# A change to a kernel

A Trainium2 kernel in raw Bass. Each change is traced through the code before it is run; then its result is given, and at the end why.

## The inputs

From the reference program:

~~~python
D_MODEL = 1024
BATCH = 1
SEQ = 256
DEPTH = 1
PLE_DIM = 256
CONV_WIDTH = D_MODEL // 2
CONV_HEADS = 8
CONV_K = 3
SGU_WIDTH = D_MODEL // 2
SGU_HEADS = 8
SGU_HEAD_DIM = SGU_WIDTH // SGU_HEADS
CHUNK = 128
MIX_WIDTH = CONV_WIDTH + SGU_WIDTH
IN_PROJ_WIDTH = 3 * CONV_WIDTH + 2 * SGU_WIDTH
N_GROUPS = 4
EXPERTS_PER_GROUP = 8
TOP_K_INNER = 2
D_EXPERT = D_MODEL // 2
EPS = 1e-6
CHUNK_2 = 64
CONV_DIM = D_MODEL // 2
CONV_WIDTH_2 = 31
N_HEADS = 8
HEAD_DIM = 64
ATT_DIM = N_HEADS * HEAD_DIM
QBLOCK = 128
D_FF = ((8 * D_MODEL + 3 * 256 - 1) // (3 * 256)) * 256
IN_COLS = 2 * CONV_DIM + 3 * ATT_DIM + 2 * D_MODEL
_drawn_inputs = setup_inputs
def setup_inputs(seed=0):
    out = dict(first_inputs(seed))
    for name, value in second_inputs(seed + 1).items():
        if name != "x":
            out[name + "_2"] = value
    return out
def setup_inputs(seed=0):
    import zlib
    import numpy as np
    out = dict(_drawn_inputs(seed))
    spreads = {}
    factors = {'b_group': 2.791,
     'b_router': 3.754,
     'g_ple': 6.17,
     'conv_ln_b_2': 5.093,
     'b_conv_branch_2': 2.992}
    for name, (base, spread) in spreads.items():
        noise = np.random.default_rng([zlib.crc32(name.encode()), seed]).standard_normal(out[name].shape)
        drawn = base * np.exp(spread * noise) if base else spread * noise
        out[name] = __import__('jax').numpy.asarray(drawn.astype(out[name].dtype))
    for name, factor in factors.items():
        out[name] = (out[name] * factor).astype(out[name].dtype)
    return out
~~~

## The kernel

This version passes the check below. Parts that the changes do not touch are left out, as marked.

~~~python
from contextlib import ExitStack
import numpy as np
import concourse.bass as bass
from concourse import mybir
F32 = mybir.dt.float32
R32 = mybir.dt.float32r
I32 = mybir.dt.int32
ALU = mybir.AluOpType
ACT = mybir.ActivationFunctionType
AX = mybir.AxisListType.X
M, ADD, SUB, MAX = ALU.mult, ALU.add, ALU.subtract, ALU.max
T = 256
D = 1024
# ... lines 14 to 27 stand in the diff
               ("pre2", 8), ("dw_w", 124), ("dw_b", 4), ("ln_g", 4), ("ln_b", 4), ("b_cb", 8), ("post2", 8),
               ("fpre2", 8)):
    VEC[_n] = _at
    _at += _w
N_VEC = _at
def moe_order():
    return [(k, 2 * q + r) for q in range(NP) for k in "gud" for r in range(2)]
# ... lines 35 to 42 left out
class Sig:
    def __init__(self, sem, keys, base=0):
        self.sem, self.keys, self.base, self.done = sem, list(keys), base, 0
        self.n = {k: base + i + 1 for i, k in enumerate(self.keys)}
        self.earlier = None
        assert len(self.n) == len(self.keys)
    def then(self, keys):
        later = Sig(self.sem, keys, self.base + len(self.keys))
        later.earlier = self
        return later
    def at(self, *key):
        return self.sem, self.n[key if len(key) != 1 else key[0]]
    def up(self, *key):
        key = key if len(key) != 1 else key[0]
        assert self.earlier is None or self.earlier.done == len(self.earlier.keys), (key, self.earlier.keys)
        assert self.done < len(self.keys) and self.keys[self.done] == key, (key, self.keys[self.done:self.done + 1])
        self.done += 1
        return self.sem, 1
class Chain:
    def __init__(self, sem):
        self.sem, self.n = sem, 0
    def up(self):
        self.n += 1
        return self.sem, 1
    def at(self):
        return self.sem, self.n
def build(nc, dr, out_ap):
    ctx = ExitStack()
    with ctx:
        def sem(name):
            return ctx.enter_context(nc.semaphore(name))
        def sig(name, keys):
            return Sig(sem(name), keys)
        ring = ctx.enter_context(nc.sbuf_tensor("ring", [128, RING, SLOT], F32))
        ring_at = nc.sbuf_base - 4 * RING * SLOT
# ... lines 78 to 83 stand in the diff
        NAR = 22528
        arena = ctx.enter_context(nc.sbuf_tensor("arena", [128, NAR], F32))
        arena_at = nc.sbuf_base - 4 * NAR
        ps = [ctx.enter_context(nc.psum_tensor(f"ps{i}", [128, 512], F32)) for i in range(8)]
        def A(at, *shape):
            n = 1
            for s in shape:
                n *= s
            assert at + n <= NAR, (at, n)
            v = arena[:, at:at + n]
            if len(shape) == 2:
                v = v.rearrange("p (a b) -> p a b", a=shape[0])
            elif len(shape) == 3:
                v = v.rearrange("p (a b c) -> p a b c", a=shape[0], b=shape[1])
            return v
        def rounded(name, at, *shape):
            return nc.alloc_sbuf_tensor_at(name, [128, *shape], R32, offset=arena_at + 4 * at)
        ident = cst[:, C_ID:C_ID + 128]
        U = cst[:, C_U:C_U + 128]
        tri = cst[:, C_TRI:C_TRI + 128]
# ... lines 104 to 109 stand in the diff
        order = stream()
        index = {k: i for i, k in enumerate(order)}
        moe_at = {k: i for i, k in enumerate(moe_order())}
        ring_sem = [sem(f"ring{i}") for i in range(10)]
        s_half = sem("half")
# ... lines 115 to 123 left out
        def slot(*key):
            return view(place[index[key]][0])
        def loaded(*key):
            k, n = place[index[key]]
            return ring_sem[k], 16 * n
# ... lines 129 to 173 left out
        gu = sig("gu", [(q, k) for q in range(NP) for k in "gu"])
# ... lines 175 to 185 left out
        def split_hi(e, n):
            for i in range(split_to["act"], min(n, len(pieces))):
# ... lines 188 to 190 left out
                elif j == 0:
                    e.wait_ge(*loaded(name, m))
# ... lines 193 to 197 left out
                e.activation(wh(i), raw_piece(i), ACT.Copy).then_inc(*hi.up(i))
            split_to["act"] = max(split_to["act"], min(n, len(pieces)))
        def split_lo(e, n):
            for i in range(split_to["dve"], min(n, len(pieces))):
                e.wait_ge(*hi.at(i))
                e.tensor_tensor(wl(i), raw_piece(i), wh(i), SUB).then_inc(*lo.up(i))
            split_to["dve"] = max(split_to["dve"], min(n, len(pieces)))
        def mm(e, o, l, r, first, final):
            return e.matmul(o, l, r, start=first, stop=final, skip_group_check=True)
        def three(e, out, name, n, j, xh, xl, ready=None, cn=8, sub=None):
# ... lines 208 to 218 left out
            k.then_inc(*proj.up(name, n, j if sub is None else 2 * j + sub))
# ... lines 220 to 236 left out
        def mean(e, out, src, w, ready, key):
            n = len(ready)
            for c in range(n):
                e.wait_ge(*ready[c])
                k = mm(e, out, w, src[:, c, :], c == 0, c == n - 1)
            k.then_inc(*means.up(key))
        means = sig("means", ["r1", "r3", "r4", "r5", "mu", "var", "r6", "r7"])
        roots = sig("roots", ["r1", "rt", "vv", "r2", "r3", "r4", "r45", "rs", "r6", "r7", "o0", "o1"])
        recips = sig("recips", ["r1", "rt", "vv", "r2", "r3", "r4", "r45", "rs", "r6", "r7", "o0", "o1"])
        def root(e, key, dst, src):
            e.activation(dst, src, ACT.Sqrt, bias=eps[:, 0:1]).then_inc(*roots.up(key))
# ... lines 248 to 261 stand in the diff
        Z = A(o + 2048, 4, 258)
        CR = A(o + 3080, 4, 256)
# ... lines 264 to 270 stand in the diff
        MIXH, MIXL = rounded("mix_h", 6144, 8, 256), rounded("mix_l", 4096, 8, 256)
        LB = SM[:, 0:36]
        RT, VS, VM, VV, R2 = (SM[:, x:x + 2] for x in (40, 42, 44, 46, 48))
        R2P = SM[:, 704:708].rearrange("p (n i) -> p n i", n=2)
        wsv = WS[:, 0:4, :].rearrange("p a (h t) -> p (a h) t", h=2)
# ... lines 276 to 279 left out
        u_ = sig("u", range(4))
# ... lines 281 to 284 left out
        cgate = sig("cgate", range(4))
        zx = sig("zx", range(4))
        conv = sig("conv", range(4))
        sgu = sig("sgu", range(4))
        mixed = sig("mixed", range(4))
        mix_h = xg_h.then([4, 5, 6, 7, 0, 1, 2, 3])
        bgate = sig("bgate", range(4))
        mix = xg.then([4, 5, 6, 7, 0, 1, 2, 3])
        wrg = sig("wrg", range(8))
        x1 = sig("x1", [(0, 0), (0, 1), (1, 0), (1, 1)])
        turned = sig("turned", range(4))
# ... lines 296 to 301 stand in the diff
        def mixer_pe(e):
            for j in range(4):
                three(e, ps[3 + j][:, 0:256], "in1", 0, j, XGH, XGL, xg if j == 0 else None)
# ... lines 305 to 316 left out
            for j in range(4):
                e.wait_ge(*u_.at(j))
# ... lines 319 to 321 left out
            for j in range(4):
                b = 3 + j
                e.wait_ge(*zx.at(j))
# ... lines 325 to 329 left out
                k.then_inc(*sgu.up(j))
            for j in range(4):
                e.wait_ge(*cgate.at(j))
                three(e, ps[CB[j]][:, 0:256], "in1", 4, j, XGH, XGL)
        def out1_pe(e):
# ... lines 335 to 337 left out
            def turn(n):
                e.wait_ge(*x1.at(n, 1))
                for q in (2 * n, 2 * n + 1):
                    e.wait_ge(*mixed.at(q))
                    for cc in range(2):
                        for i in range(2):
                            k = e.transpose(ps[3 + q][:, (cc * 2 + i) * 128:(cc * 2 + i) * 128 + 128],
                                            XK[:, i, (2 * q + cc) * 128:(2 * q + cc) * 128 + 128], ident)
                    k.then_inc(*turned.up(q))
# ... lines 347 to 363 left out
        def mixer_dve(e):
# ... lines 365 to 400 left out
            for j in range(4):
                e.wait_ge(*proj.at("in1", 2, j))
                e.tensor_tensor(CR[:, j, :], ps[CB[j]][:, 0:256], R2B, M).then_inc(*cgate.up(j))
                split_lo(e, j + 15)
            for j in range(4):
                z = Z[:, j, 2:258]
                e.wait_ge(*proj.at("in1", 3, j))
                e.wait_ge(*cgate.at(j))
                e.tensor_tensor(z, ps[3 + j][:, 0:256], CR[:, j, :], M).then_inc(*zx.up(j))
                e.wait_ge(*zx.at(j))
                e.tensor_scalar(CR[:, j, :], z, vcol("w_conv", 8 + j), None, M).then_inc(*vc.up())
                for k in (1, 0):
                    e.wait_ge(*vc.at())
                    e.scalar_tensor_tensor(out=CR[:, j, :], in0=Z[:, j, k:k + 256], scalar=vcol("w_conv", 4 * k + j),
                                           in1=CR[:, j, :], op0=M, op1=ADD).then_inc(*vc.up())
                e.wait_ge(*vc.at())
                e.tensor_tensor(CR[:, j, :], CR[:, j, :], R1B, M).then_inc(*conv.up(j))
                split_lo(e, j + 19)
            e.wait_ge(l_bb, 32)
            for j in range(4):
                mj = Z[:, j, 2:258]
                mx = mj.rearrange("p (i t) -> p i t", i=2)
                e.wait_ge(*sgu.at(j))
                e.wait_ge(*conv.at(j))
                e.scalar_tensor_tensor(out=mx[:, 0, :], in0=ps[3 + j][:, 0:128], scalar=vcol("g_sgu", j),
                                       in1=BB[:, j, :], op0=M, op1=ADD).then_inc(*vc.up())
                e.scalar_tensor_tensor(out=mx[:, 1, :], in0=ps[3 + j][:, 128:256], scalar=vcol("g_sgu", j),
                                       in1=BB[:, j, :], op0=M, op1=ADD).then_inc(*vc.up())
# ... lines 429 to 431 left out
            for j in range(4):
                e.wait_ge(*mix_h.at(4 + j))
                e.tensor_tensor(MIXL[:, 4 + j, :], Z[:, j, 2:258], MIXH[:, 4 + j, :], SUB).then_inc(*mix.up(4 + j))
            for j in range(4):
# ... lines 436 to 438 left out
                e.tensor_tensor(MIXL[:, j, :], CR[:, j, :], MIXH[:, j, :], SUB).then_inc(*mix.up(j))
# ... lines 440 to 443 left out
        def out1_dve(e):
            e.wait_ge(l_wr, 16)
            for c in range(8):
                e.tensor_scalar(wr[:, c, :], wr[:, c, :], vcol("g_ffn", c), None, M).then_inc(*wrg.up(c))
            def part(n, i):
                x = XK[:, i, n * 512:n * 512 + 512]
                e.wait_ge(*proj.at("out1", n, i))
                e.tensor_tensor(x, x, ps[CB[2 * n + i]][:, :], ADD).then_inc(*x1.up(n, i))
            def copied(q):
                e.wait_ge(*turned.at(q))
# ... lines 454 to 456 left out
            part(0, 0)
            part(0, 1)
            part(1, 0)
# ... lines 460 to 465 stand in the diff
        r2sum = sig("r2sum", [0])
        def mixer_act(e):
            e.preload_act_table_set("sqrt_and_others")
            e.wait_ge(l_xT, 16)
            e.wait_ge(l_vec, 16)
            for c in range(8):
                e.activation(XGH[:, c, :], XT[:, c, :], ACT.Copy, scale=vcol("g_mix", c)).then_inc(*xg_h.up(c))
# ... lines 473 to 478 left out
            for i in range(2):
                if i:
                    e.wait_ge(*ac.at())
                e.activation(VG.rearrange("p a b -> p (a b)"), XK[:, i, :], ACT.Square, scale=1.0 / 32,
                             accum_out=RT[:, i:i + 1]).then_inc(*ac.up())
            e.wait_ge(*ac.at())
            root(e, "rt", RT, RT)
            for j in range(4):
                e.wait_ge(*u_.at(j))
                e.activation(UG[:, j, :], UG[:, j, :], ACT.Gelu_apprx_tanh).then_inc(*gelu_u.up(j))
            split_hi(e, 12)
            e.wait_ge(*recips.at("rt"))
# ... lines 491 to 502 left out
            for j in range(4):
                e.wait_ge(*mixed.at(j))
                e.activation(MIXH[:, 4 + j, :], Z[:, j, 2:258], ACT.Copy).then_inc(*mix_h.up(4 + j))
            for j in range(4):
                e.wait_ge(*bgate.at(j))
                e.activation(MIXH[:, j, :], CR[:, j, :], ACT.Copy).then_inc(*mix_h.up(j))
                split_hi(e, j + 23)
        def out1_act(e):
            def copied(q):
                e.wait_ge(*turned.at(q))
                e.activation(XT[:, 2 * q:2 * q + 2, :].rearrange("p a b -> p (a b)"), ps[3 + q][:, :],
                             ACT.Copy).then_inc(*xT1_a.up(q))
            def squares(n):
                for i in range(2):
                    e.wait_ge(*x1.at(n, i))
                    if n or i:
                        e.wait_ge(*s2.at(n, 0) if i else s2.at(n - 1, 1))
                    e.activation(CR[:, 0:2, :].rearrange("p a b -> p (a b)"), XK[:, i, n * 512:n * 512 + 512],
                                 ACT.Square, scale=1.0 / 32, accum_out=R2P[:, n, i:i + 1]).then_inc(*s2.up(n, i))
            split_hi(e, FIRST)
# ... lines 523 to 528 stand in the diff
            root(e, "r2", R2, R2)
        def mixer_pool(e):
# ... lines 531 to 536 left out
        at = [50]
        def small(n):
            v = SM[:, at[0]:at[0] + n]
            at[0] += n
            assert at[0] <= 704
            return v
# ... lines 543 to 550 left out
        v1, oh1, e1min = small(2), two(8), small(2)
        e2 = two(8)
        v2, oh2, e2min = small(2), two(8), small(2)
        dv, ex = small(2), small(2)
        inb = two(8)
        mask = small(64).rearrange("p (i g e) -> p i g e", i=2, g=4)
        mk = mask.rearrange("p i g e -> p i (g e)")
        pos = two(32)
        cm = small(1)
# ... lines 560 to 571 stand in the diff
        logit = sig("logit", range(2))
        def route_pe(e):
            e.wait_ge(*masked.at(0))
            mm(e, ps[3][:, 0:32], U, mk[:, 0, :], True, True)
            mm(e, ps[3][:, 32:64], U, mk[:, 1, :], True, False)
            mm(e, ps[3][:, 32:64], one, mk[:, 0, :], False, True)
            mm(e, ps[3][:, 64:96], one, mk[:, 0, :], True, False)
            mm(e, ps[3][:, 64:96], one, mk[:, 1, :], False, True).then_inc(*counted.up(0))
        def route_act(e):
            e.preload_act_table_set("exp_and_others")
            e.wait_ge(*gmax.at("neg"))
# ... lines 583 to 593 stand in the diff
                e.tensor_reduce(mx, src, AX, ALU.max).then_inc(*vc.up())
                e.wait_ge(*vc.at())
                e.tensor_tensor(eq, src, mx.unsqueeze(2).to_broadcast([128, 2, n]), ALU.is_equal).then_inc(*vc.up())
# ... lines 597 to 601 left out
                e.tensor_tensor(eq, i8, mn.unsqueeze(2).to_broadcast([128, 2, n]), ALU.is_equal).then_inc(*vc.up())
            e.wait_ge(*lg.at(0))
            e.wait_ge(l_lb, 16)
            e.wait_ge(*recips.at("r2"))
            for i in range(2):
                e.scalar_tensor_tensor(out=LG[:, i, :], in0=ps[3 + i][:, 0:36], scalar=R2[:, i:i + 1], in1=LB, op0=M,
                                       op1=ADD).then_inc(*logit.up(i))
            e.wait_ge(l_cst, 16)
            e.wait_ge(*logit.at(1))
# ... lines 611 to 617 left out
            for i in range(2):
                e.tensor_reduce(es[:, i, :], em[:, i].rearrange("p g e -> p e g"), AX, ADD).then_inc(*vc.up())
# ... lines 620 to 622 left out
            e.scalar_tensor_tensor(out=e2, in0=oh1, scalar=-1e30, in1=es, op0=M, op1=ADD).then_inc(*vc.up())
            e.wait_ge(*vc.at())
            first_max(e2, 8, v2, oh2, e2min)
            e.tensor_tensor(dv, v2, v1, SUB).then_inc(*gap.up(0))
            e.wait_ge(*vc.at())
            e.tensor_tensor(inb, oh1, oh2, ADD).then_inc(*vc.up())
            e.wait_ge(*vc.at())
            for i in range(2):
# ... lines 631 to 636 stand in the diff
                                   op0=ADD, op1=M).then_inc(*vc.up())
            e.wait_ge(*vc.at())
            e.tensor_scalar(pos, pos, -1.0, None, ADD).then_inc(*slots.up(0))
            e.tensor_reduce(cm, ps[3][:, 64:96], AX, ALU.max).then_inc(*vc.up())
            e.wait_ge(*vc.at())
            e.tensor_scalar(flag[:], cm, float(CAP), None, ALU.is_gt).then_inc(*flagged.up(0))
        def combine_dve(e):
            e.wait_ge(*egap.at(0))
            e.tensor_scalar(den, ex, 1.0, None, ADD).then_inc(*vc.up())
# ... lines 646 to 656 left out
            for i in range(2):
                e.scalar_tensor_tensor(out=inn[:, i, :], in0=oh2[:, i, :], scalar=w2[:, i:i + 1], in1=inn[:, i, :],
                                       op0=M, op1=ADD).then_inc(*vc.up())
            e.wait_ge(*vc.at())
            for i in range(2):
# ... lines 662 to 752 stand in the diff
                    for f in range(4):
                        for r in range(2):
# ... lines 755 to 783 stand in the diff
                    for y in range(2):
                        for c in range(2):
                            k = mm(e, ps[PB[h]][:, y * 256:y * 256 + 256],
# ... lines 787 to 838 stand in the diff
                        e.wait_ge(*acc.at(q - 1, z))
# ... lines 840 to 869 stand in the diff
                        e.wait_ge(*ppm.at(h))
# ... lines 871 to 893 stand in the diff
        WD = A(6144 + 1024, 4, 128)
# ... lines 895 to 901 stand in the diff
        ov_gu = sig("ov_gu", [(x, j, z) for x in range(NE) for j in range(4) for z in range(2)])
        ov_s = sig("ov_s", [(x, j) for x in range(NE) for j in range(4)])
        ov_h = sig("ov_h", [(x, j, k) for x in range(NE) for j in range(4) for k in range(2)])
        ov_d = sig("ov_d", [(x, j) for x in range(NE) for j in range(8)])
        ov_y = sig("ov_y", [(x, j) for x in range(NE) for j in range(8)])
        def over(e, body):
            e.wait_ge(*flagged.at(0))
            e.wait_ge(*acc.at(NP - 1, 3))
            v = e.value_load(flag[0:1, 0:1], min_val=0, max_val=1)
            with e.If(v > 0):
# ... lines 912 to 922 stand in the diff
                k = e.transpose(ps[0][0:32, i * 128:i * 128 + 128], CO[:, i, :], ident)
            k.then_inc(*ov_x.up("co"))
            e.wait_ge(*ov_in.at("co"))
            for x in range(NE):
                if x:
                    e.wait_ge(*ov_h.at(x - 1, 3, 1))
                mm(e, ps[1][:, 0:256], ident[0:32, x:x + 1].to_broadcast([32, 128]), COT[0:32, :], True,
                   True).then_inc(*ov_b.up(x))
                for j in range(4):
                    if j:
                        e.wait_ge(*ov_h.at(x, j - 1, 1))
                    for z, key in enumerate("gu"):
                        e.wait_ge(ov_l[key], 16 * (4 * x + j + 1))
# ... lines 936 to 939 left out
                for j in range(8):
# ... lines 941 to 943 left out
                    elif x:
                        e.wait_ge(*ov_y.at(x - 1, 7))
                    for f in range(4):
# ... lines 947 to 952 stand in the diff
            e.tensor_scalar(CO, pos, float(CAP) - 0.5, None, ALU.is_ge).then_inc(*ov_in.up("cut"))
            e.wait_ge(*ov_in.at("cut"))
            e.tensor_tensor(CO, CO, cb, M).then_inc(*ov_in.up("kept"))
            e.wait_ge(*ov_x.at("co"))
            e.tensor_copy(COT[0:32, :], ps[0][0:32, 0:256]).then_inc(*ov_in.up("co"))
            for x in range(NE):
# ... lines 959 to 967 left out
                for j in range(8):
# ... lines 969 to 971 left out
                    e.tensor_tensor(XT[:, j, :], XT[:, j, :], ps[4][:, 0:256], ADD).then_inc(*ov_y.up(x, j))
        def over_act(e):
            for x in range(NE):
                for j in range(4):
                    for z, key in enumerate("gu"):
                        src = dr["moe"][moe_at[key, x]].rearrange("p (c n) -> p c n", c=8)[:, :, j * 128:j * 128 + 128]
                        if j:
# ... lines 979 to 984 stand in the diff
                        e.wait_ge(*ov_h.at(x, j - 1, 1))
                    elif x:
                        e.wait_ge(*ov_h.at(x - 1, 3, 1))
                    e.activation(OS, ps[2][:, 0:256], ACT.Silu).then_inc(*ov_s.up(x, j))
# ... lines 989 to 1026 left out
        def ple_pe(e):
            for j in range(8):
# ... lines 1029 to 1033 left out
                if j >= 4:
                    if j == 4:
                        e.wait_ge(*recips.at("r3"))
# ... lines 1037 to 1041 left out
        def ple_act_2(e):
            for c in range(8):
                if c % 2 == 0:
                    e.wait_ge(*acc.at(NP - 1, c // 2))
# ... lines 1046 to 1076 left out
        def ple_dve_2(e):
# ... lines 1078 to 1082 left out
            def scale(j):
# ... lines 1084 to 1087 left out
            def add(j):
                e.wait_ge(*gate.at(j))
                e.wait_ge(*pp.at(j // 2))
                e.tensor_tensor(TM[:, j % 4, :], TM[:, j % 4, :], PP[:, j, :], M).then_inc(*gated.up(j))
                e.wait_ge(*gated.at(j))
                e.tensor_tensor(XT[:, j, :], XT[:, j, :], TM[:, j % 4, :], ADD).then_inc(*x3.up(j))
                e.wait_ge(*x3.at(j))
                e.tensor_scalar(XN[:, j, :], XT[:, j, :], vcol("g_final", j), None, M).then_inc(*xn.up(j))
# ... lines 1096 to 1498 left out
        up = mg_l.then(range(8))
# ... lines 1500 to 1574 left out
        bank = {u: n % 7 for n, u in enumerate(uses)}
        before = {u: uses[n - 7] if n >= 7 else None for n, u in enumerate(uses)}
# ... lines 1577 to 1809 left out
def _layout(i):
# ... lines 1811 to 1818 left out
    pp = i["w_ple_proj"][0]
# ... lines 1820 to 1848 left out
    r["vec"] = np.ascontiguousarray(np.concatenate(v, 1))
    c = np.zeros((128, N_CST), np.float32)
    k = np.arange(128)
    c[:, C_ID:C_ID + 128] = np.eye(128)
    c[:, C_U:C_U + 128] = k[:, None] < k[None]
    c[:, C_TRI:C_TRI + 128] = k[:, None] >= k[None]
    nmd = np.where(k[:, None] < k[None], 0.0, -1e30)
    c[:, C_NM:C_NM + 128] = nmd
# ... lines 1857 to 1862 stand in the diff
    import concourse.bacc as bacc
    from concourse.bass_utils import run_bass_kernel_spmd
    nc = bacc.Bacc("TRN2", target_bir_lowering=False, num_devices=1, dynamic_dma_scratch_size=128)
# ... lines 1866 to 1874 left out
~~~

## The check

Each version is built for the chip and then run in the instruction-level simulator with its race detector on. The run must end, and the outputs must be finite and agree with the reference within bounds. A version can fail by a data race, a semaphore race, a deadlock, NaN or inf, wrong values, a read of memory that it has not written, or a refusal by the build. The simulator fills memory that was never written with NaN and refuses most reads of bytes that still belong to an earlier tile.

## Change 1, to the kernel above

~~~diff
--- before.py
+++ after.py
@@ -14,14 +14,15 @@
 NE = 32
 CAP = 64
 NP = NE // 2
+NQ = NE // 4
 EPS = 1e-6
 RING = 8
 N0 = 7
 N1 = N0 + 97
 SLOTS = ([0, 1, 2, 3, 8, 0, 1], [2, 3, 8, 0, 1, 9, 5, 7, 4, 6], [2, 3, 0, 1])
 SLOT = 4096
-C_ID, C_U, C_TRI, C_NM, C_IOTA, C_IX = 0, 128, 256, 384, 768, 832
-N_CST = 840
+C_ID, C_U, C_TRI, C_NM, C_IOTA, C_IX, C_SLOT = 0, 128, 256, 384, 768, 832, 840
+N_CST = 841
 VEC = {}
 _at = 0
 for _n, _w in (("g_mix", 8), ("w_conv", 12), ("g_sgu", 4), ("g_ffn", 8), ("g_ple", 8), ("g_final", 8),
@@ -78,6 +79,7 @@
         cst = ctx.enter_context(nc.sbuf_tensor("cst", [128, N_CST], F32))
         vec = ctx.enter_context(nc.sbuf_tensor("vec", [128, N_VEC], F32))
         wr = ctx.enter_context(nc.sbuf_tensor("wr", [128, 8, 36], F32))
+        SCT = nc.alloc_sbuf_tensor_at("sct", [128, 256], R32, offset=nc.sbuf_base - 4 * 8 * 36)
         ones = ctx.enter_context(nc.sbuf_tensor("ones", [128, 3, 128], F32))
         flag = ctx.enter_context(nc.sbuf_tensor("flag", [128, 1], I32))
         eps = ctx.enter_context(nc.sbuf_tensor("eps", [128, 1], F32))
@@ -104,6 +106,7 @@
         nm = cst[:, C_NM:C_NM + 384]
         iota = cst[:, C_IOTA:C_IOTA + CAP]
         ix8 = cst[:, C_IX:C_IX + 8]
+        place_of = cst[:, C_SLOT:C_SLOT + 1]
         one, inv1024, inv512 = ones[:, 0, :], ones[:, 1, :], ones[:, 2, :]
         def vcol(name, i):
             return vec[:, VEC[name] + i:VEC[name] + i + 1]
@@ -248,14 +251,15 @@
         def recip(e, key, dst):
             e.wait_ge(*roots.at(key))
             e.reciprocal(dst, dst).then_inc(*recips.up(key))
-        vc, ac, gc = Chain(sem("dve_steps")), Chain(sem("act_steps")), Chain(sem("pool_steps"))
+        vc, ac = Chain(sem("dve_steps")), Chain(sem("act_steps"))
         l_xT, l_vec, l_xk, l_bb, l_ws, l_cst, l_wr, l_pT, l_lb, l_gb = (
             sem("l_" + n) for n in ("xT", "vec", "xk", "bb", "ws", "cst", "wr", "pT", "lb", "gb"))
         s_out = sem("s_out")
         XT = A(0, 8, 256)
         XK = A(2048, 2, 1024)
         SQ0 = A(6144, 8, 256)
-        PP = A(8192, 8, 256)
+        WS = A(8192, 8, 256)
+        PP = A(4096, 8, 256)
         o = 12288
         VG = A(o, 2, 512)
         UG = A(o + 1024, 4, 256)
@@ -264,7 +268,6 @@
         BB = A(o + 4104, 4, 128)
         PT = A(o + 4864, 2, 256)
         SM = A(o + 5384, 720)
-        WS = PP
         R2B = A(9216, 256)
         R1B = A(9472, 256)
         XGH, XGL = rounded("in_h", 10240, 8, 256), rounded("in_l", 0, 8, 256)
@@ -296,6 +299,21 @@
         xT1_v, xT1_a = sig("xT1_v", [0, 2]), sig("xT1_a", [1, 3])
         s2 = sig("x1_squares", [(n, i) for n in range(2) for i in range(2)])
         lg = sig("lg", [0])
+        X1H, X1L = rounded("x1_h", 8192, 2, 1024), rounded("x1_l", 2048, 2, 1024)
+        x1_h = sig("x1_h", [(n, i) for n in range(2) for i in range(2)])
+        x1_l = sig("x1_l", [(n, i) for n in range(2) for i in range(2)])
+        def x1_hi(e, n):
+            for i in range(2):
+                e.wait_ge(*x1.at(n, i))
+                e.activation(X1H[:, i, n * 512:n * 512 + 512], XK[:, i, n * 512:n * 512 + 512],
+                             ACT.Copy).then_inc(*x1_h.up(n, i))
+        def x1_lo(e, n):
+            e.wait_ge(*turned.at(2 * n + 1))
+            for i in range(2):
+                e.wait_ge(*s2.at(n, i))
+                e.wait_ge(*x1_h.at(n, i))
+                e.tensor_tensor(X1L[:, i, n * 512:n * 512 + 512], XK[:, i, n * 512:n * 512 + 512],
+                                X1H[:, i, n * 512:n * 512 + 512], SUB).then_inc(*x1_l.up(n, i))
         def xT1(q):
             return xT1_a.at(q) if q % 2 else xT1_v.at(q)
         CB = [0, 1, 2, 7]
@@ -460,6 +478,7 @@
             copied(0)
             part(1, 1)
             copied(2)
+            x1_lo(e, 0)
             e.wait_ge(*s2.at(1, 1))
             e.tensor_tensor(R2, R2P[:, 0, :], R2P[:, 1, :], ADD).then_inc(*r2sum.up(0))
             recip(e, "r2", R2)
@@ -523,6 +542,7 @@
             copied(1)
             e.wait_ge(*mix.at(3))
             squares(0)
+            x1_hi(e, 0)
             copied(3)
             squares(1)
             e.wait_ge(*r2sum.at(0))
@@ -560,12 +580,12 @@
         comb = small(64).rearrange("p (i g e) -> p i g e", i=2, g=4)
         cb = comb.rearrange("p i g e -> p i (g e)")
         den, w1, w2, inn = small(2), small(2), small(2), two(8)
-        X1H = A(4096, 2, 1024)
+        RW = small(4).rearrange("p (k n) -> p k n", k=2)
+        GW = small(128).rearrange("p (i e n) -> p i e n", i=2, e=NE)
         gmax = sig("gmax", ["neg"])
         gexp = sig("gexp", range(2))
         gap = sig("gap", [0])
         egap = sig("egap", [0])
-        x1h_ = sig("x1h", range(2))
         masked = sig("masked", [0])
         counted = sig("counted", [0])
         flagged = sig("flagged", [0])
@@ -583,11 +603,9 @@
             for i in range(2):
                 e.activation(gex[:, i, :], GL[:, i, :], ACT.Exp, bias=ngm[:, i:i + 1],
                              accum_out=gs[:, i:i + 1]).then_inc(*gexp.up(i))
+            x1_hi(e, 1)
             e.wait_ge(*gap.at(0))
             e.activation(ex, dv, ACT.Exp).then_inc(*egap.up(0))
-            e.wait_ge(*recips.at("r2"))
-            for i in range(2):
-                e.activation(X1H[:, i, :], XK[:, i, :], ACT.Copy, scale=R2[:, i:i + 1]).then_inc(*x1h_.up(i))
         def route_dve(e):
             def first_max(src, n, mx, eq, mn):
                 i8 = ix8[:, 0:n].unsqueeze(1).to_broadcast([128, 2, n])
@@ -631,6 +649,7 @@
                 k = e.tensor_tensor(mask[:, i], inb[:, i, :].unsqueeze(1).to_broadcast([128, 4, 8]),
                                     goh[:, i, :].unsqueeze(2).to_broadcast([128, 4, 8]), M)
             k.then_inc(*masked.up(0))
+            x1_lo(e, 1)
             e.wait_ge(*counted.at(0))
             e.wait_ge(*masked.at(0))
             e.scalar_tensor_tensor(out=pos, in0=ps[3][:, 0:64].rearrange("p (i e) -> p i e", i=2), scalar=1.0, in1=mk,
@@ -662,91 +681,128 @@
                 k = e.tensor_tensor(comb[:, i], inn[:, i, :].unsqueeze(1).to_broadcast([128, 4, 8]),
                                     goh[:, i, :].unsqueeze(2).to_broadcast([128, 4, 8]), M)
             k.then_inc(*combined.up(0))
+            e.wait_ge(*combined.at(0))
+            for i in range(2):
+                e.tensor_scalar(GW[:, i, :, 1], cb[:, i, :], R2[:, i:i + 1], None, M)
+                k = e.tensor_scalar(GW[:, i, :, 0], cb[:, i, :], 0.0, R2[:, i:i + 1], M, ADD)
+            k.then_inc(*weights.up(0))
         m = o + 2048
-        YS = A(2048, 1024)
-        SB = [A(m + 256 * k, 2, 2, CAP) for k in range(2)]
-        SC = A(m + 512, 2, 2, CAP)
-        SCT = [A(x, 256) for x in (m + 768, m + 1024, 3072)]
-        SG = A(m + 1280, 512)
-        HD = A(m + 1792, 512)
-        HT = A(m + 2304, 4, 128)
-        HC = [A(6144 + 1024 * k, 8, 2 * CAP) for k in range(2)]
+        SB = rounded("sb", m, 2, 256)
+        SBF = SB[:, :, :].bitcast(F32).rearrange("p i (e s) -> p i e s", e=4)
+        HD = A(m + 512, 512)
+        HT = A(m + 1024, 4, 128)
+        YH, YL = rounded("y_h", m + 1536, 512), rounded("y_l", m + 2048, 512)
+        POT = A(m + 2560, 256)
+        HC = A(6144, 8, 4 * CAP)
         assert m + 2816 <= o + 4864
         slots = sig("slots", [0])
         combined = sig("combined", [0])
-        picked = sig("picked", range(NP))
-        weighed = sig("weighed", range(NP))
-        gat = sig("gat", [(q, z) for q in range(NP) for z in range(2)])
-        hc_ = sig("hc", [(q, z) for q in range(NP) for z in range(2)])
-        b4_pe = [("sc", 0), ("sc", 1), ("h", 0)]
-        for q in range(1, NP):
-            b4_pe += ([("sc", q + 1)] if q < NP - 1 else []) + [("h", q)]
-        ctr = sig("ctr", b4_pe)
-        b4 = sig("b4", b4_pe)
+        weights = conv.then([0])
+        pos_t = sig("pos_t", ["turned"])
+        pot = sig("pot", [0])
+        picked = u_.then(range(NQ))
+        gat = sig("gat", [(g, k) for g in range(NQ) for k in range(4)])
+        hc_ = sig("hc", [(g, k) for g in range(NQ) for k in range(4)])
+        spread = sgu.then(range(NP))
+        wm = sig("wm", range(NP))
+        sct = zx.then(range(NP))
+        rw = cgate.then(range(NP))
+        ctr = sig("ctr", range(NP))
+        b4 = sig("b4", range(NP))
         silu = sig("silu", range(NP))
         hid = sig("hid", range(NP))
-        ys = sig("ys", [(q, n) for q in range(NP) for n in range(2)])
+        yh = sig("yh", [(q, n) for q in range(NP) for n in range(2)])
+        yl = sig("yl", [(q, n) for q in range(NP) for n in range(2)])
         scat = sig("scat", [(q, z) for q in range(NP) for z in range(4)])
         acc = sig("acc", [(q, z) for q in range(NP) for z in range(4)])
         pp = sig("pp", range(4))
         PB = (7, 2, 3, 7)
         ZB = [7, 5, 6, 7]
-        def after_b4(e, *key):
-            i = b4_pe.index(key)
-            if i:
-                e.wait_ge(*b4.at(*b4_pe[i - 1]))
         def moe_pe(e):
-            def gather(q):
-                e.wait_ge(*picked.at(q))
-                if q == 0:
-                    e.wait_ge(*x1h_.at(1))
-                for z in range(2):
-                    if q == 0 and z == 1:
+            def gather(g):
+                e.wait_ge(*picked.at(g))
+                if g == 0:
+                    e.wait_ge(*x1_l.at(1, 1))
+                for k in range(4):
+                    if g == 0 and k == 1:
                         e.wait_ge(*slots.at(0))
                         e.wait_ge(*flagged.at(0))
+                    if k >= 2:
+                        e.wait_ge(*hc_.at(g, k - 2))
+                    elif g:
+                        e.wait_ge(*(sct.at(2 * g - 1) if k else rw.at(2 * g)))
+                    for y in range(2):
+                        c = 2 * k + y
+                        for i in range(2):
+                            for v in (X1H, X1L):
+                                z = mm(e, ps[2 + k % 2][:, y * 256:y * 256 + 256], v[:, i, c * 128:c * 128 + 128], SB[:, i, :],
+                                       i == 0 and v is X1H, i == 1 and v is X1L)
+                    z.then_inc(*gat.up(g, k))
+            def turn_places():
+                e.wait_ge(*slots.at(0))
+                e.wait_ge(*logit.at(1))
+                for i in range(2):
+                    k = e.transpose(ps[4][0:32, i * 128:i * 128 + 128], pos[:, i, :], ident)
+                k.then_inc(*pos_t.up("turned"))
+            def weigh(q):
+                bk = 2 if q else 1
+                if q == 0:
+                    e.wait_ge(*weights.at(0))
+                else:
+                    e.wait_ge(*hc_.at((q - 1) // 2, 2))
+                    e.wait_ge(*rw.at(q - 1))
                     if q == 3:
-                        e.wait_ge(*pp.at(1 + z))
-                    elif q:
-                        e.wait_ge(*hc_.at(q - 1, z))
-                    for c in range(4):
-                        for i in range(2):
-                            k = mm(e, ps[2 + z][:, c * 128:c * 128 + 128],
-                                   X1H[:, i, (4 * z + c) * 128:(4 * z + c) * 128 + 128],
-                                   SB[q % 2][:, i].rearrange("p e s -> p (e s)"), i == 0, i == 1)
-                    k.then_inc(*gat.up(q, z))
-            def turn(q):
-                e.wait_ge(*weighed.at(q))
-                after_b4(e, "sc", q)
-                for i in range(2):
-                    k = e.transpose(ps[4][:, i * 128:i * 128 + 128], SC[:, i].rearrange("p e s -> p (e s)"), ident)
-                k.then_inc(*ctr.up("sc", q))
-            def gate_up(q):
-                hc = HC[q % 2]
-                e.wait_ge(*hc_.at(q, 1))
-                for bk, key in ((0, "g"), (1, "u")):
-                    wv = [slot(key, 2 * q + r).rearrange("p (c n) -> p c n", c=8) for r in range(2)]
-                    e.wait_ge(*loaded(key, 2 * q))
-                    e.wait_ge(*loaded(key, 2 * q + 1))
+                        e.wait_ge(*pp.at(1))
+                for r in range(2):
+                    for i in range(2):
+                        k = mm(e, ps[bk][64 * r:64 * r + 64, 0:2], SBF[:, i, 2 * (q % 2) + r, :],
+                               GW[:, i, 2 * q + r, :], i == 0, i == 1)
+                k.then_inc(*wm.up(q))
+            def places(q):
+                e.wait_ge(*hc_.at(q // 2, 3))
+                e.wait_ge(*(sct.at(q - 1) if q else pot.at(0)))
+                if q == 2:
+                    e.wait_ge(*pp.at(2))
+                for r in range(2):
+                    x = 2 * q + r
+                    k = mm(e, ps[3][64 * r:64 * r + 64, 0:256], ident[0:NE, x:x + 1].to_broadcast([NE, CAP]), POT[0:NE, :], True,
+                           True)
+                k.then_inc(*spread.up(q))
+                if q + 1 < NP:
+                    if q % 2:
+                        e.wait_ge(*picked.at((q + 1) // 2))
+                    weigh(q + 1)
+            def half(q, key):
+                bk = "gu".index(key)
+                wv = [slot(key, 2 * q + r).rearrange("p (c n) -> p c n", c=8) for r in range(2)]
+                e.wait_ge(*loaded(key, 2 * q))
+                e.wait_ge(*loaded(key, 2 * q + 1))
+                if bk == 0:
+                    e.wait_ge(*hc_.at(q // 2, 0))
                     if q:
-                        e.wait_ge(*(hid if bk else silu).at(q - 1))
-                    for c in range(8):
-                        for r in range(2):
-                            k = mm(e, ps[bk][64 * r:64 * r + 64, :], hc[:, c, 64 * r:64 * r + 64], wv[r][:, c, :],
-                                   c == 0, c == 7)
-                    k.then_inc(*gu.up(q, key))
-                    if key == "g" and 1 <= q < NP - 1:
-                        turn(q + 1)
+                        e.wait_ge(*silu.at(q - 1))
+                elif q:
+                    e.wait_ge(*hid.at(q - 1))
+                else:
+                    e.wait_ge(*rw.at(0))
+                for c in range(8):
+                    if bk == 0 and c % 2 == 0:
+                        e.wait_ge(*hc_.at(q // 2, c // 2))
+                    for r in range(2):
+                        x = CAP * (2 * (q % 2) + r)
+                        k = mm(e, ps[bk][64 * r:64 * r + 64, :], HC[:, c, x:x + CAP], wv[r][:, c, :], c == 0, c == 7)
+                k.then_inc(*gu.up(q, key))
             def down_turn(q):
                 e.wait_ge(*hid.at(q))
-                after_b4(e, "h", q)
+                e.wait_ge(*(b4.at(q - 1) if q else pot.at(0)))
                 for f in range(4):
                     k = e.transpose(ps[4][:, f * 128:f * 128 + 128], HD[:, f * 128:f * 128 + 128], ident)
-                k.then_inc(*ctr.up("h", q))
+                k.then_inc(*ctr.up(q))
             def down(q):
                 wv = [slot("d", 2 * q + r).rearrange("p (c n) -> p c n", c=4) for r in range(2)]
                 e.wait_ge(*loaded("d", 2 * q))
                 e.wait_ge(*loaded("d", 2 * q + 1))
-                e.wait_ge(*b4.at("h", q))
+                e.wait_ge(*b4.at(q))
                 for n in range(2):
                     if q:
                         e.wait_ge(*acc.at(q - 1, 1 + n))
@@ -755,29 +811,27 @@
                             k = mm(e, ps[5 + n][64 * r:64 * r + 64, :], HT[:, f, 64 * r:64 * r + 64],
                                    wv[r][:, f, n * 512:n * 512 + 512], f == 0, f == 3)
                     k.then_inc(*dn.up(q, n))
-            def scatter(q):
-                e.wait_ge(*b4.at("sc", q))
-                for z in range(4):
-                    if z % 2 == 0:
-                        e.wait_ge(*ys.at(q, z // 2))
-                    if z == 1:
-                        e.wait_ge(*ys.at(q, 0))
-                    if z == 0 and q == 1:
-                        e.wait_ge(*pp.at(3))
-                    elif z == 0 and q:
+            def scatter(q, n):
+                e.wait_ge(*sct.at(q))
+                e.wait_ge(*yl.at(q, n))
+                for z in (2 * n, 2 * n + 1):
+                    if z == 0 and q:
                         e.wait_ge(*acc.at(q - 1, 3))
                     if z == 3:
                         e.wait_ge(*acc.at(q, 0))
+                        if q == 1:
+                            e.wait_ge(*pp.at(3))
                     for y in range(2):
-                        k = mm(e, ps[ZB[z]][:, y * 256:y * 256 + 256], YS[:, (2 * z + y) * 128:(2 * z + y) * 128 + 128],
-                               SCT[q % 3], True, True)
+                        f = (2 * z + y) * 128 - 512 * n
+                        mm(e, ps[ZB[z]][:, y * 256:y * 256 + 256], YH[:, f:f + 128], SCT[:, :], True, False)
+                        k = mm(e, ps[ZB[z]][:, y * 256:y * 256 + 256], YL[:, f:f + 128], SCT[:, :], False, True)
                     k.then_inc(*scat.up(q, z))
             def project_p():
                 w = slot("pproj", 0).rearrange("p (c n) -> p c n", c=4)
                 e.wait_ge(*loaded("pproj", 0))
                 e.wait_ge(l_pT, 16)
-                e.wait_ge(*acc.at(0, 3))
-                e.wait_ge(*hc_.at(2, 1))
+                e.wait_ge(*acc.at(1, 0))
+                e.wait_ge(*hc_.at(1, 3))
                 for h in range(4):
                     if h == 3:
                         e.wait_ge(*pp.at(0))
@@ -787,52 +841,64 @@
                                    w[:, c, (2 * h + y) * 128:(2 * h + y) * 128 + 128], PT[:, c, :], c == 0, c == 1)
                     k.then_inc(*ppm.up(h))
             gather(0)
+            turn_places()
             for q in range(NP):
                 if q == 2:
                     project_p()
-                gate_up(q)
+                half(q, "g")
                 if q == 0:
-                    turn(0)
-                    turn(1)
+                    weigh(0)
+                half(q, "u")
                 if q:
-                    scatter(q - 1)
+                    scatter(q - 1, 1)
                 down_turn(q)
-                if q + 1 < NP:
-                    gather(q + 1)
+                places(q)
+                if q % 2 and q + 1 < NP:
+                    gather((q + 1) // 2)
                 down(q)
-            scatter(NP - 1)
+                scatter(q, 0)
+            scatter(NP - 1, 1)
         def moe_dve(e):
-            def pick(q):
+            def pick(g):
+                if g:
+                    e.wait_ge(*gat.at(g - 1, 3))
+                    e.wait_ge(*wm.at(2 * g - 1))
+                for i in range(2):
+                    k = e.tensor_tensor(SB[:, i, :].rearrange("p (e s) -> p e s", e=4),
+                                        iota.unsqueeze(1).to_broadcast([128, 4, CAP]),
+                                        pos[:, i, 4 * g:4 * g + 4].unsqueeze(2).to_broadcast([128, 4, CAP]), ALU.is_equal)
+                k.then_inc(*picked.up(g))
+            def gathered(g):
+                if g:
+                    e.wait_ge(*gu.at(2 * g - 1, "u"))
+                for k in range(4):
+                    gain = vec[:, VEC["g_ffn"] + 2 * k:VEC["g_ffn"] + 2 * k + 2].unsqueeze(2).to_broadcast([128, 2, 256])
+                    e.wait_ge(*gat.at(g, k))
+                    e.tensor_tensor(HC[:, 2 * k:2 * k + 2, :], ps[2 + k % 2][:, :].rearrange("p (c s) -> p c s", c=2),
+                                    gain, M).then_inc(*hc_.up(g, k))
+            def weighed(q):
+                e.wait_ge(*wm.at(q))
                 if q >= 2:
-                    e.wait_ge(*gat.at(q - 2, 1))
-                for i in range(2):
-                    k = e.tensor_tensor(SB[q % 2][:, i], iota.unsqueeze(1).to_broadcast([128, 2, CAP]),
-                                        pos[:, i, 2 * q:2 * q + 2].unsqueeze(2).to_broadcast([128, 2, CAP]), ALU.is_equal)
-                k.then_inc(*picked.up(q))
-            def weigh(q):
-                e.wait_ge(*picked.at(q))
+                    e.wait_ge(*silu.at(q - 2))
+                    e.wait_ge(*hid.at(q - 2))
+                e.tensor_copy(RW[:, q % 2, :], ps[2 if q else 1][:, 0:2]).then_inc(*rw.up(q))
+            def placed(q):
+                e.wait_ge(*spread.at(q))
                 if q:
-                    e.wait_ge(*ctr.at("sc", q - 1))
-                for i in range(2):
-                    k = e.tensor_tensor(SC[:, i], SB[q % 2][:, i],
-                                        cb[:, i, 2 * q:2 * q + 2].unsqueeze(2).to_broadcast([128, 2, CAP]), M)
-                k.then_inc(*weighed.up(q))
-            def gathered(q):
-                if q >= 2:
-                    e.wait_ge(*gu.at(q - 2, "u"))
-                for z in range(2):
-                    g = vec[:, VEC["g_ffn"] + 4 * z:VEC["g_ffn"] + 4 * z + 4].unsqueeze(2).to_broadcast([128, 4, 128])
-                    e.wait_ge(*gat.at(q, z))
-                    e.tensor_tensor(HC[q % 2][:, 4 * z:4 * z + 4, :], ps[2 + z][:, :].rearrange("p (c s) -> p c s", c=4),
-                                    g, M).then_inc(*hc_.up(q, z))
+                    e.wait_ge(*scat.at(q - 1, 3))
+                else:
+                    e.wait_ge(*lg.at(0))
+                e.tensor_scalar(SCT[:, :], ps[3][:, 0:256], place_of, None, ALU.is_equal).then_inc(*sct.up(q))
             def hidden(q):
                 e.wait_ge(*silu.at(q))
                 e.wait_ge(*gu.at(q, "u"))
-                if q:
-                    e.wait_ge(*ctr.at("h", q - 1))
-                e.tensor_tensor(HD, ps[1][:, :], SG, M).then_inc(*hid.up(q))
-            def add(q):
-                for z in range(4):
+                e.scalar_tensor_tensor(out=HD, in0=ps[1][:, :], scalar=RW[:, q % 2, 1:2], in1=HD, op0=M,
+                                       op1=M).then_inc(*hid.up(q))
+            def rest(q, n):
+                e.wait_ge(*yh.at(q, n))
+                e.tensor_tensor(YL[:, :], ps[5 + n][:, :], YH[:, :], SUB).then_inc(*yl.up(q, n))
+            def add(q, n):
+                for z in (2 * n, 2 * n + 1):
                     x = XT[:, 2 * z:2 * z + 2, :].rearrange("p a b -> p (a b)")
                     e.wait_ge(*scat.at(q, z))
                     if q:
@@ -840,30 +906,27 @@
                     e.tensor_tensor(x, x, ps[ZB[z]][:, :], ADD).then_inc(*acc.up(q, z))
             e.wait_ge(*slots.at(0))
             pick(0)
+            gathered(0)
             combine_dve(e)
-            e.wait_ge(*combined.at(0))
-            gathered(0)
+            e.wait_ge(*pos_t.at("turned"))
+            e.tensor_copy(POT[0:NE, :], ps[4][0:NE, 0:256]).then_inc(*pot.up(0))
+            weighed(0)
             for q in range(NP):
+                hidden(q)
+                if q:
+                    add(q - 1, 1)
+                placed(q)
                 if q + 1 < NP:
-                    pick(q + 1)
-                    if q:
-                        weigh(q + 1)
-                if q == 0:
-                    hidden(0)
-                    weigh(0)
-                    weigh(1)
-                else:
-                    hidden(q)
-                    add(q - 1)
-                if q + 1 < NP:
-                    gathered(q + 1)
-            add(NP - 1)
+                    weighed(q + 1)
+                if q % 2 == 0 and q + 2 < NP:
+                    pick(q // 2 + 1)
+                if q % 2 and q + 1 < NP:
+                    gathered((q + 1) // 2)
+                rest(q, 0)
+                add(q, 0)
+                rest(q, 1)
+            add(NP - 1, 1)
         def moe_act(e):
-            def turned_to(q):
-                if q >= 3:
-                    e.wait_ge(*scat.at(q - 3, 3))
-                e.wait_ge(*ctr.at("sc", q))
-                e.activation(SCT[q % 3], ps[4][:, 0:256], ACT.Copy).then_inc(*b4.up("sc", q))
             for q in range(NP):
                 if q == 2:
                     for h in range(4):
@@ -871,23 +934,21 @@
                         e.activation(PP[:, 2 * h:2 * h + 2, :].rearrange("p a b -> p (a b)"), ps[PB[h]][:, :],
                                      ACT.Copy).then_inc(*pp.up(h))
                 e.wait_ge(*gu.at(q, "g"))
+                e.wait_ge(*rw.at(q))
                 if q:
-                    e.wait_ge(*hid.at(q - 1))
-                e.activation(SG, ps[0][:, :], ACT.Silu).then_inc(*silu.up(q))
-                if 1 <= q < NP - 1:
-                    turned_to(q + 1)
-                if q == 0:
-                    turned_to(0)
-                    turned_to(1)
-                e.wait_ge(*ctr.at("h", q))
+                    e.wait_ge(*ctr.at(q - 1))
+                e.activation(HD, ps[0][:, :], ACT.Silu, scale=RW[:, q % 2, 0:1]).then_inc(*silu.up(q))
+                e.wait_ge(*ctr.at(q))
                 if q:
                     e.wait_ge(*dn.at(q - 1, 1))
-                e.activation(HT.rearrange("p a b -> p (a b)"), ps[4][:, :], ACT.Copy).then_inc(*b4.up("h", q))
-                if q:
-                    e.wait_ge(*scat.at(q - 1, 3))
+                e.activation(HT.rearrange("p a b -> p (a b)"), ps[4][:, :], ACT.Copy).then_inc(*b4.up(q))
                 for n in range(2):
                     e.wait_ge(*dn.at(q, n))
-                    e.activation(YS[:, n * 512:n * 512 + 512], ps[5 + n][:, :], ACT.Copy).then_inc(*ys.up(q, n))
+                    if n:
+                        e.wait_ge(*scat.at(q, 1))
+                    elif q:
+                        e.wait_ge(*scat.at(q - 1, 3))
+                    e.activation(YH[:, :], ps[5 + n][:, :], ACT.Copy).then_inc(*yh.up(q, n))
         HO = A(10240, 8, 256)
         WG = [A(2048 + 1024 * k, 8, 128) for k in range(2)]
         OH = A(6144, 4, 256)
@@ -895,7 +956,8 @@
         OS = A(6144 + 1536, 256)
         CO = A(o, 2, 32)
         COT = A(o + 64, 256)
-        ov_in = sig("ov_in", [("x", c) for c in range(8)] + ["cut", "kept", "co"])
+        X1F = A(8192, 2, 1024)
+        ov_in = sig("ov_in", ["sum", "rows"] + [("x", c) for c in range(8)] + ["cut", "kept", "co"])
         ov_x = sig("ov_x", [("x", c) for c in range(8)] + ["co"])
         ov_b = sig("ov_b", range(NE))
         ov_l = {"g": sem("ov_lg"), "u": sem("ov_lu"), "d": sem("ov_ld")}
@@ -912,11 +974,12 @@
                 body(e)
                 e.wait_ge(*ov_y.at(NE - 1, 7))
         def over_pe(e):
+            e.wait_ge(*ov_in.at("rows"))
             for c in range(8):
                 if c:
                     e.wait_ge(*ov_in.at("x", c - 1))
                 for i in range(2):
-                    k = e.transpose(ps[0][:, i * 128:i * 128 + 128], X1H[:, i, c * 128:c * 128 + 128], ident)
+                    k = e.transpose(ps[0][:, i * 128:i * 128 + 128], X1F[:, i, c * 128:c * 128 + 128], ident)
                 k.then_inc(*ov_x.up("x", c))
             e.wait_ge(*ov_in.at("kept"))
             for i in range(2):
@@ -947,6 +1010,11 @@
                         k = mm(e, ps[4][:, 0:256], WD[:, f, :], OH[:, f, :], f == 0, f == 3)
                     k.then_inc(*ov_d.up(x, j))
         def over_dve(e):
+            e.tensor_tensor(X1F, X1H[:, :, :], X1L[:, :, :], ADD).then_inc(*ov_in.up("sum"))
+            e.wait_ge(*ov_in.at("sum"))
+            for i in range(2):
+                k = e.tensor_scalar(X1F[:, i, :], X1F[:, i, :], R2[:, i:i + 1], None, M)
+            k.then_inc(*ov_in.up("rows"))
             for c in range(8):
                 e.wait_ge(*ov_x.at("x", c))
                 e.tensor_scalar(HO[:, c, :], ps[0][:, 0:256], vcol("g_ffn", c), None, M).then_inc(*ov_in.up("x", c))
@@ -979,6 +1047,8 @@
                             e.wait_ge(*ov_gu.at(x, j - 1, 1))
                         elif x:
                             e.wait_ge(*ov_gu.at(x - 1, 3, 1))
+                        else:
+                            e.wait_ge(*ov_in.at("rows"))
                         e.dma_start(WG[z], src).then_inc(ov_l[key], 16)
                     e.wait_ge(*ov_gu.at(x, j, 0))
                     if j:
@@ -1857,6 +1927,7 @@
     c[:, C_NM + 256:C_NM + 384] = nmd
     c[:, C_IOTA:C_IOTA + CAP] = np.arange(CAP)
     c[:, C_IX:C_IX + 8] = np.arange(8) - 64.0
+    c[:, C_SLOT] = k % CAP
     r["cst"] = c
     return r
 def kernel(**inputs):
~~~

### Trace

1. Hunks in order.
 - Constants: NQ = 8; `C_SLOT` = 840, `N_CST` = 841.
 - `SCT`: R32 [128,256] laid over `wr`. `place_of`: cst column 840.
 - `gc` goes; `PP` moves to 4096, and `WS` keeps 8192.
 - `X1H` at 8192 and `X1L` at 2048 (over `XK`), with `x1_hi`/`x1_lo` called in out1 and route.
 - `RW`, `GW` taken from `SM`; `x1h_` goes; `weights` made in the combine.
 - MoE buffers, signals, PE, DVE and ACT bodies rewritten: four experts per gather, unweighted one-hots, YH/YL scatter. Banks: 0 gate, 1 up, 2/3 gather, 4 transposes, 5/6 down, 7/5/6/7 scatter.
 - Overflow: `X1F` rebuilt, "sum" and "rows" added, WG's first DMA gated.
 - Layout: column 840 = k % CAP.

2. `SCT` over `wr`. `wr` takes 4·8·36 = 1152 bytes and SCT 1024, with the offset taken right after the allocation. Could SCT be written while the router still reads `wr`? `placed(0)` does `e.wait_ge(*lg.at(0))`, which follows the router products. Column 840 is filled by `c[:, C_SLOT] = k % CAP`, and DVE waited `l_cst` in route.

3. `X1H` at 8192..10240 covers WS, R2B and R1B. The last of those readers are PE's sgu products and DVE's mixer steps, all before out1. `x1_hi` waits `x1.at(n, i)`, which follows both on DVE's queue and through PE's out1. No live reader is left.

4. `X1L` is XK in place. Half 0 has columns 0..511, read by transposes q = 0,1, by squares(0) and by the copy to X1H. `x1_lo` waits `turned.at(1)`, `s2.at(0,i)` and `x1_h.at(0,i)`; half 1 waits turned 3 and its own pair. Input and output start at the same element, so the half-split two-port mode the Trainium skill warns about for partial overlap has no shifted overlap to spoil. The fp32 tensor_tensor runs at 1× anyway.
 Deadlock? ACT runs squares(0), x1_hi(0), copied(3), squares(1); DVE has issued all four `part` calls before x1_lo(0). In route, ACT does x1_hi(1) before `gap`, and DVE's x1_lo(1) comes after `gap` was raised. Both advance.

5. `PP` at 4096..6144 replaces the old X1H and covers MIXL. It is written at q = 2, long after out1's products. Whether ple's scratch avoids 4096..6144 lies in left-out lines, as does slot 9's place. No printed line contradicts the move.

6. Arena from m = 14336: SB 512, HD 512, HT 512, YH 512, YL 512, POT 256 ends at m+2816 = o+4864, where PT begins; the assert holds with equality. Z, CR and BB lie below and are dead: DVE waited `mix_h`, ACT waited `mix.at(3)`. HC 6144..8192 covers MIXH; its writer waits `gat`, after out1 on PE.
 `SM`: GW 2·32·2 = 128 and RW 4 are added; the total rests on left-out lines and an assert at 704. The printed sizes reach 473, leaving 231 for LG and its temporaries.

7. Shared semaphores: `picked = u_.then`, `sct = zx.then`, `rw = cgate.then`, `weights = conv.then`, `spread = sgu.then`. zx, cgate and conv are raised by DVE, as are their successors; sgu and spread by PE. u_'s raiser is left out; ACT and PE both wait on it, which fits a DVE raiser. Each continuation has higher thresholds, and `up` asserts that the earlier part is finished.

8. First trips. gather(0): k=0 writes bank 2 after `x1_l.at(1,1)`; k=1 waits slots and flagged, so DVE has read the counts in bank 3; k=2,3 wait hc 0,1. `turn_places` writes bank 4 after `logit.at(1)`. Gate(0) follows each hc. weigh(0) uses bank 1 after `weights`, and up(0) waits `rw.at(0)`.
 DVE's order is pick(0), gathered(0), combine, GW, POT, weighed(0). Does it wait on something PE issues later? pos_t and wm(0) both precede up(0), so no. Silu(0) waits gate and rw(0); hidden(0) waits silu and up.
 down_turn(0) has pot. places(0) has hc(0,3), raises spread, then weigh(1) takes bank 2 with hc(0,2) and rw(0). DVE placed(0), weighed(1), pick(1) wait gat(0,3) and wm(1), so SB is free.

9. Output side, q = 0. down writes 5 and 6; ACT copies 5 to YH; `rest` subtracts, after yh; `scatter(0,0)` waits sct and yl, so bank 5 can be reused by z=1. ACT's n=1 copy waits scat(0,1), and DVE's second `rest` follows add(0,0), which waited scat(0,1). YH and YL are free each time. down(1) waits acc(0,1) and acc(0,2), the readers of 5 and 6.

10. q = 1. scatter(0,1) waits acc(0,0) for bank 7. placed(1) waits scat(0,3). Then picked(1), weigh(2) in bank 2 with rw(1); DVE weighed(2) waits silu(0) and hid(0) before replacing RW slot 0. gather(1) waits rw(2) and sct(1), then hc(1,0), hc(1,1); `gathered(1)` waits gu(1,"u") before overwriting HC. No cycle: rw(2) and sct(1) precede gathered(1) on DVE.

11. q = 2. project_p waits acc(1,0) and hc(1,3), covering banks 7, 2, 3; h=3 waits pp(0). scatter(1,1)'s z=3 has acc(1,0) and pp(3). places(2) has pp(2); weigh(3) has pp(1). ACT copies PP after finishing q=1, whose last wait, scat(1,1), PE issues before project_p. Closed.
 Last trip: places(15) skips weigh, gather(7) ran at q = 13, and the tail scatter(15,1) meets add(15,1).

12. Operands and flags. The gather groups run i, hi/lo in sequence per y; a second `start` in the bank clears only finished groups' bits. Scatter does YH start, YL add per y. weigh's two groups use partitions 0..63 and 64..127, separate quadrants. Gather and scatter pairs are both R32; weigh uses the F32 view of SB. One PSUM input per DVE instruction throughout.

13. Values. GW holds R2 and cb·R2; one-hot columns pick them per slot. HC lacks R2, which Silu's scale and hidden's scalar restore; the combine weight moves before down, which is linear. Empty slots give zero rows. places broadcasts expert x's positions, and equality with k%64 gives the transposed one-hot; -1 and positions ≥ 64 match nothing. Hi plus lo keeps nearly full precision.

14. Overflow. X1F = X1H + X1L, then R2, each behind a wait; PE waits "rows". WG at 2048 would destroy X1L, but x=0, j=0 waits "rows" for both z. Every new ov_in key is raised in list order.

15. Forecast: no fault stands in the printed lines. The riskiest new access is SB's and bank 2's reuse between weigh and gather, closed by `rw.at(2 * g)` and pick's `wm.at(2 * g - 1)`. What remains open is PP's new place against unseen ple scratch. A pass is expected.

Verdict before the run: it passes the check (chance of passing: 77 in 100).

### Result

The version passed the check. It also gave the right result on a Trainium2 chip.

## Why change 1 passed

A near version failed with a data race:

~~~text
PsumBankConflict: PSUM bank conflict (core 0): DVE READ(ps3) and the earlier PE WRITE(ps3) both use PSUM bank 3, partitions 0-31, and nothing orders them: the earlier instruction is PE instruction #667 and engine DVE is only synchronized with PE instructions through #665.
Prior Instruction I-919 :  PE Matmult out=[dt.float32@ps3_set+256:[[512, 64], [1, 2]]] in=[dt.float32@arena_set+18261:[[22528, 128], [1, 2]], dt.float32@sb_58_set+384:[[512, 128], [1, 64]]] start_tensor_calc=False stop_tensor_calc=True tile_size=(128, 64) tile_position=(0, 0) 
[cut]
~~~

From that version to this one:

~~~diff
--- before.py
+++ after.py
@@ -728,13 +728,8 @@
                         e.wait_ge(*slots.at(0))
                         e.wait_ge(*flagged.at(0))
-                    if g == 2 and k < 2:
-                        e.wait_ge(*pp.at(1 + k))
-                    elif k >= 2:
+                    if k >= 2:
                         e.wait_ge(*hc_.at(g, k - 2))
                     elif g:
-                        e.wait_ge(*hc_.at(g - 1, k + 2))
-                    if g and k == 1:
-                        e.wait_ge(*sct.at(2 * g - 1))
-                        e.wait_ge(*rw.at(2 * g))
+                        e.wait_ge(*(sct.at(2 * g - 1) if k else rw.at(2 * g)))
                     for y in range(2):
                         c = 2 * k + y
@@ -751,23 +746,22 @@
                 k.then_inc(*pos_t.up("turned"))
             def weigh(q):
-                bk, at = (1, 0) if q == 0 else (3, 256)
+                bk = 2 if q else 1
                 if q == 0:
                     e.wait_ge(*weights.at(0))
+                else:
+                    e.wait_ge(*hc_.at((q - 1) // 2, 2))
+                    e.wait_ge(*rw.at(q - 1))
+                    if q == 3:
+                        e.wait_ge(*pp.at(1))
                 for r in range(2):
                     for i in range(2):
-                        k = mm(e, ps[bk][64 * r:64 * r + 64, at:at + 2], SBF[:, i, 2 * (q % 2) + r, :],
+                        k = mm(e, ps[bk][64 * r:64 * r + 64, 0:2], SBF[:, i, 2 * (q % 2) + r, :],
                                GW[:, i, 2 * q + r, :], i == 0, i == 1)
                 k.then_inc(*wm.up(q))
             def places(q):
-                if q == 0:
-                    e.wait_ge(*pot.at(0))
-                    e.wait_ge(*hc_.at(0, 3))
-                elif q == 2:
+                e.wait_ge(*hc_.at(q // 2, 3))
+                e.wait_ge(*(sct.at(q - 1) if q else pot.at(0)))
+                if q == 2:
                     e.wait_ge(*pp.at(2))
-                else:
-                    e.wait_ge(*sct.at(q - 1))
-                    e.wait_ge(*rw.at(q))
-                    if q % 2 == 0:
-                        e.wait_ge(*hc_.at(q // 2, 3))
                 for r in range(2):
                     x = 2 * q + r
@@ -888,6 +882,5 @@
                     e.wait_ge(*silu.at(q - 2))
                     e.wait_ge(*hid.at(q - 2))
-                bk, at = (1, 0) if q == 0 else (3, 256)
-                e.tensor_copy(RW[:, q % 2, :], ps[bk][:, at:at + 2]).then_inc(*rw.up(q))
+                e.tensor_copy(RW[:, q % 2, :], ps[2 if q else 1][:, 0:2]).then_inc(*rw.up(q))
             def placed(q):
                 e.wait_ge(*spread.at(q))
~~~

The easiest place to break is PSUM bank 3, where `placed` reads the position spread while PE moves on to the next pair's weights. `places(q)` raises `spread`, then calls `weigh(q + 1)`. Before reading `ps[3][:, 0:256]`, DVE's `placed(q)` waits `spread.at(q)` and an earlier PE signal, `scat.at(q - 1, 3)` or, for q = 0, `lg.at(0)`, so nothing orders it against that next product.

In the near version `weigh` wrote `ps3` at column 256. The message prints `ps3_set+256` and `sb_58_set+384`: that is i = 1, expert slot 2, so an odd q with r = 0. DVE is synchronized through #665, which fits the `spread` increment; #667 is then the second `weigh` product. The reader, whose line is cut, is likely `placed(q - 1)`. Disjoint columns do not help. By the Trainium skill's PSUM page, two engines may not access one bank and quadrant together. The message applies the same rule.

Here `bk = 2 if q else 1` moves the product out of bank 3. Bank 2 needs its own order: `hc_.at((q - 1) // 2, 2)` and `rw.at(q - 1)` free it for `weigh`, `pp.at(1)` covers the projection, and `gather` waits `rw.at(2 * g)`. Bank 3 is freed for `places` by `sct.at(q - 1)` and `hc_.at(q // 2, 3)`, with `pp.at(2)` after the projection. This version passed on the chip; no chip run of the near one is shown.

The trace in hindsight. Steps 8 and 10 decided it: they put `weigh` in bank 2 and name `hc_`, `rw` and `sct`. They reach the outcome without stating the nearest danger, `placed(q)` reading bank 3 while `weigh(q + 1)` runs, so the reasons are partial.

Step 6's reason is incomplete: "Z, CR and BB lie below and are dead", by `mix_h` and `mix.at(3)`. After `mix.at(3)`, `squares` still writes `CR[:, 0:2, :]`, m+1032 to m+1544, under HT and YH. What orders later users is `s2`, which `x1_lo` waits before `gather(0)`.

Steps 2, 3, 5, 6 and 7 rest partly on left-out lines: `lg`'s raiser, mixer readers, PP's later use, SM's total and u_'s raiser. The pass settles these for the checked run. Whether that run entered the overflow path of step 14 is not shown.

To carry over. When a product is placed in spare columns of a PSUM bank, check every other engine's read of that bank that can still be running, because disjoint columns do not separate accesses. When it moves to another bank, check that the waits of both banks' next writers move with it.
